# Transformer layer with attention, pooled features and product-key expert lookup

A Trainium2 kernel in raw Bass, and a series of changes to it. Each change is traced through the code, then its result is given.

The last part of the kernel runs two loops of 128 slabs, one slab per expert block. In the first loop PE forms the h products, ACT applies `Gelu` and SP stores the result in `gel_dram`, while one-hot tables become gates in `g_dram`; DVE also runs the top-k quarters and the dots of the two sparse tiles on rows that Pool gathers into a ring of six. In the second loop `weigh` multiplies the reloaded gelu rows by the gates into two slots of `Aw`, ACT and DVE split each slab into `Ah` and `Al`, PE accumulates the product with the split `v`, and the sparse items go on beside it. Each engine works in program order, and counting semaphores such as `a_mul`, `a_hi`, `a_lo`, `item_ok` and `row_in` order the engines against each other.

## The inputs

The reference program's inputs, by name, type and shape:

~~~text
x_prompt: float32 [1, 512, 1024]
x_sample: float32 [1, 256, 1024]
norm1_g: float32 [1, 1024]
w_in: float32 [1, 1024, 1280]
pool_w: float32 [1, 4, 128, 128]
pool_scale: float32 [1, 512]
q_norm_g: float32 [1, 64]
k_norm_g: float32 [1, 64]
w_out: float32 [1, 1024, 1024]
norm2_g: float32 [1, 1024]
peer_wq: float32 [1, 1024, 2048]
peer_subkeys: float32 [1, 8, 2, 128, 128]
peer_u: float32 [1, 16384, 1024]
peer_v: float32 [1, 16384, 1024]
~~~

## The kernel

This version passes the check below. Parts that the changes do not touch are left out, as marked.

~~~python
import numpy as np
from contextlib import ExitStack
import concourse.bass as bass
from concourse import mybir
P = 128
D = 1024
KD = D // P
SEQ_TILES = ((0, 4), (4, 2))
TT = 6
TOK = TT * P
HALF = TOK // 2
WC = 256
N_WIN, N_WOUT, HEADS = 5, 4, 8
N_W = N_WIN + N_WOUT + HEADS
QK = 640
K_COL, V_COL, POOL_COL = 512, 640, 768
ZW = 1280
NK = 128
TOPK = 16
EPS = 1e-6
LOWEST = -3.4028234663852886e38
GRID_W, ROPE_HALF, ROPE_THETA = 64, 32, 10000.0
WINDOWS = (2, 4, 8, 16)
DT = 4
NDEN, NSPA = DT * P, (TT - DT) * P
BLK = 32
NBLK = NDEN // BLK
SG = 4
NG_DEN = NDEN // SG
CH = 8
RING = 6
DOTS = 2 * NK
SBUF0 = 16512
ITEMS = 2 * DOTS
def group_slab(g):
    return 5 + g * 116 // NG_DEN
def topk_slab(q):
    return q * 90 // NK
def dots_by(e):
    return min(e + 1, 90) + 3 * max(e - 89, 0)
def items_by(e):
    return min(ITEMS, dots_by(NK - 1) + (ITEMS - dots_by(NK - 1)) * (e + 1) // 125)
GELU_LATE = min(e for e in range(NK) if items_by(e) >= DOTS) + 2
class Steps:
    def __init__(self, eng, sem):
        self.eng, self.sem, self.n = eng, sem, 0
    def did(self, instruction):
        instruction.then_inc(self.sem, 1)
        self.n += 1
        return self.n
    def settle(self):
        self.eng.wait_ge(self.sem, self.n)
    def step(self, instruction):
        self.did(instruction)
        self.settle()
    def rewind(self):
        self.settle()
        self.eng.sem_inc(self.sem, -self.n)
        self.n = 0
def build(nc, io):
    F32, F32R, U32 = mybir.dt.float32, mybir.dt.float32r, mybir.dt.uint32
    ALU, ACT, AX = mybir.AluOpType, mybir.ActivationFunctionType, mybir.AxisListType
    ds = bass.ds
    ctx = ExitStack()
    with ctx:
        def sb(name, words, dt=F32):
            return ctx.enter_context(nc.sbuf_tensor(name, [P, words], dt))
        def sem(name):
            return ctx.enter_context(nc.semaphore(name))
        def at(name, word, words, dt=F32):
            return nc.alloc_sbuf_tensor_at(name, [P, words], dt, offset=SBUF0 + 4 * word)
        FTh_ = at("feat_hi", 0, 6144, F32R)
        FTl_ = at("feat_lo", 6144, 6144, F32R)
# ... lines 74 to 76 left out
        A_ = at("arena_a", 24576, 17664)
        B_ = at("arena_b", 42240, 5760)
        KV_ = at("keys_values", 48000, 3840, F32R)
# ... lines 80 to 85 left out
        SP_ = at("sparse", 48000, 3840)
# ... lines 87 to 93 left out
        ps = ctx.enter_context(nc.psum_tensor("ps", [P, 8, 512], F32))
# ... lines 95 to 133 left out
        def yt(t):
            return y[:, t, :] if t < DT else SP_[:, (t - DT) * D:(t - DT + 1) * D]
# ... lines 136 to 163 left out
        CV = view(B_, 2944, HEADS, TOPK)
        IDX = view(B_, 3072, 2, P)
        CE = view(B_, 3328, HEADS, TOPK)
# ... lines 167 to 202 left out
        u_in = [sem(f"u_in{i}") for i in range(3)]
        u_hi, u_lo, h_mm, gelu_ok = (sem(n) for n in ("u_hi", "u_lo", "h_mm", "gelu_ok"))
        gel_out = [sem(f"gel_out{i}") for i in range(3)]
        s_load = [sem(f"s_load{i}") for i in range(2)]
        s_read, oh2_ok, oh1_ok, ohg_ok, g_mm, g_ev = (
            sem(n) for n in ("s_read", "oh2_ok", "oh1_ok", "ohg_ok", "g_mm", "g_ev"))
        g_out = [sem(f"g_out{i}") for i in range(2)]
        ce_ok, ce_exp, gate_ok, gts_ok, par_tr, par_ev = (
            sem(n) for n in ("ce_ok", "ce_exp", "gate_ok", "gts_ok", "par_tr", "par_ev"))
        ids_ok = [sem(f"ids_ok{i}") for i in range(2)]
        row_in = [sem(f"row_in{i}") for i in range(RING)]
        item_ok, hid_gelu = sem("item_ok"), sem("hid_gelu")
        v_in = [sem(f"v_in{i}") for i in range(4)]
        gel_in = [sem(f"gel_in{i}") for i in range(4)]
        G_in = [sem(f"G_in{i}") for i in range(2)]
        a_mul, a_hi, a_lo, v_hi, v_lo, a_mm, acc_done, acc_ev, done = (
            sem(n) for n in ("a_mul", "a_hi", "a_lo", "v_hi", "v_lo", "a_mm", "acc_done", "acc_ev", "done"))
        dve_step, zero_v = sem("dve_step"), sem("zero_v")
        score_tiles = (4, 5, 0, 1, 2, 3)
        spilled = {1: 0, 2: 1, 3: 2, 5: 3}
        topk_tiles = (1, 2, 3, 5)
        softmax_tiles = (0, 4, 1, 2, 3, 5)
        softmax_step = {t: topk_slab(32 * i + 31) + 1 for i, t in enumerate(topk_tiles)}
        softmax_step[0] = softmax_step[4] = -1
        flip_slab = {t: softmax_step[t] + 3 for t in range(DT)}
        def groups_in(e):
            return [g for g in range(NG_DEN) if group_slab(g) == e]
        def quarters_in(e):
            return [q for q in range(NK) if topk_slab(q) == e]
        x_tiles = [io["x_prompt"][0, P * t:P * t + P, :] for t in range(4)] + \
                  [io["x_sample"][0, P * t:P * t + P, :] for t in range(2)]
        out_tiles = [io["y_prompt"][0, P * t:P * t + P, :] for t in range(4)] + \
                    [io["y_sample"][0, P * t:P * t + P, :] for t in range(2)]
        smalls = [(ident[:, :], io["ident"]), (iota[:, :], io["iota"]),
                  (poolw[:, :], io["pool_w"]), (gqk, io["gqk"].partition_broadcast(P)),
                  (B_[:, 5376:5760], io["rope"])]
        s_dram, gel_dram, g_dram, y_dram = io["s_dram"], io["gel_dram"], io["g_dram"], io["y_dram"]
        units = [(q, hh, t + i) for q, (t0, n) in enumerate(SEQ_TILES) for t in range(0, n, 2)
                 for hh in range(2) for i in range(2)]
        NG = len(units) // 2
        NU = len(units)
        def pe_split_product(out, lh, ll, rh, rl, first, last):
            nc.tensor.matmul(out, lh, rh, start=first, stop=False)
            nc.tensor.matmul(out, lh, rl, start=False, stop=False)
            return nc.tensor.matmul(out, ll, rh, start=False, stop=last)
        block = ctx.enter_context(nc.Block())
        @block.sync
        def _(sp):
            def load_xt(k):
                sp.dma_start(xst[:, k, :], io["xT"][:, k, :]).then_inc(xt_in[k], 16)
            def load_w(n, slot):
                sp.dma_start(Wr[:, slot, :, :], io["w_all"][ds(n, 1), :, :, :].squeeze(0)).then_inc(w_in[slot], 16)
# ... lines 255 to 281 left out
            def load_u(e):
                sp.dma_start(ur[e % 3], io["uT"][e]).then_inc(u_in[e % 3], 16)
            sp.wait_ge(y_ev, 6 + 24)
            load_u(0)
            def load_scores(i):
                t, h = topk_tiles[i // 8], i % 8
                sp.dma_start(s_in[:, i % 2, :, :], s_dram[h, :, spilled[t], :].rearrange("p (a b) -> p a b", a=2)
                             ).then_inc(s_load[i % 2], 16)
            for h in range(HEADS):
                if h + 11 < N_W:
                    sp.wait_ge(w_lo, h + 10)
                    load_w(h + 11, (h + 11) % 2)
                if h == 6:
                    sp.wait_ge(w_lo, 16)
                    load_u(1)
                    load_u(2)
                sp.wait_ge(s_ev, 6 * h + 6)
                sp.dma_start(s_dram[h], s_sb[:, h % 2, :, :]).then_inc(s_out[h % 2], 16)
            sp.wait_ge(s_out[0], 16 * 4)
            load_scores(0)
            sp.wait_ge(s_out[1], 16 * 4)
            load_scores(1)
            for e in range(3):
                sp.wait_ge(u_lo, e + 1)
                load_u(e + 3)
            def store_g(b, piece):
                sp.dma_start(g_dram[b, :, 32 * piece:32 * piece + 32, :],
                             Gst[:, b % 2, 32 * piece:32 * piece + 32, :]).then_inc(g_out[b % 2], 16)
            def load_v(e):
                sp.dma_start(vr[:, e % 4, :], io["v"][e]).then_inc(v_in[e % 4], 16)
            def load_gel(e):
                sp.dma_start(gel2[:, e % 4, :], gel_dram[e]).then_inc(gel_in[e % 4], 16)
            def load_gates(c, piece):
                b0 = 4 * piece
                sp.dma_start(G2[c % 2][:, b0:b0 + 4, :, :],
                             g_dram[b0:b0 + 4, :, CH * c:CH * c + CH, :].rearrange("b p e t -> p b e t")
                             ).then_inc(G_in[c % 2], 16)
            v_first = group_slab(8 * NBLK - 9) + 6
            for e in range(NK):
                for q in quarters_in(e - 1):
                    i = q // 4
                    if q % 4 == 0 and i + 2 < 32:
                        sp.wait_ge(s_read, i + 1)
                        load_scores(i + 2)
                for b in range(NBLK):
                    for piece in range(4):
                        if e == group_slab(8 * b + 7) + 1 + (piece if b < NBLK - 1 else 0):
                            sp.wait_ge(g_ev, 8 * b + 8)
                            store_g(b, piece)
                if v_first <= e < v_first + 4:
                    if e == v_first:
                        sp.wait_ge(g_out[0], 16 * 4 * (NBLK // 2))
                    load_v(e - v_first)
                if e == v_first + 4:
                    sp.wait_ge(g_mm, NG_DEN)
                    for x in range(4):
                        load_gel(x)
                if e == v_first + 5:
                    sp.wait_ge(g_out[1], 16 * 4 * (NBLK // 2))
                    sp.wait_ge(gts_ok, 2)
                    for piece in range(4):
                        load_gates(0, piece)
                sp.wait_ge(gelu_ok, e + 1)
                sp.dma_start(gel_dram[e], gel[:, e % 3, :]).then_inc(gel_out[e % 3], 16)
                if e + 6 < NK:
                    sp.wait_ge(u_lo, e + 4)
                    load_u(e + 6)
            for x in range(3):
# ... lines 350 to 356 left out
            for x in range(2):
                sp.wait_ge(a_mul, x + 1)
                load_gel(x + 4)
            for e in range(NK):
                if e + 6 < NK:
                    sp.wait_ge(a_mul, e + 3)
                    load_gel(e + 6)
                if e + 7 < NK:
# ... lines 365 to 368 left out
                if e == CH + 1:
                    for t in range(DT):
                        sp.dma_start(yf[:, t, :], y_dram[t]).then_inc(y_in, 16)
            for s in range(2):
                sp.wait_ge(item_ok, ITEMS - 1 + s)
                sp.dma_start(out_tiles[DT + s], yt(DT + s)).then_inc(done, 16)
            for t in range(DT):
                sp.wait_ge(acc_ev, 2 * t + 2)
# ... lines 377 to 379 left out
        def _(act):
            act.sem_inc(exp_ok, 3)
            act.sem_inc(z_ev, 6)
            def w_split_hi(n):
                act.wait_ge(w_in[n % 2], 16 * (n // 2 + 1))
                if 2 <= n < 2 + N_WIN:
                    act.wait_ge(z_mm, 6 * (n - 1))
                elif n >= 2:
                    act.wait_ge(y_mm, 6 * (n - 1 - N_WIN))
                nc.scalar.activation(Wh[:, n % 2, :, :], Wr[:, n % 2, :, :], ACT.Copy).then_inc(w_hi, 1)
# ... lines 390 to 404 left out
            def z_out(c):
                for t in range(TT):
                    if c == 3 and t == 1:
                        act.wait_ge(var10, 1)
                        nc.scalar.activation(rs10, tmp10, ACT.Sqrt).then_inc(root10, 1)
                    act.wait_ge(z_mm, 6 * c + t + 1)
                    nc.scalar.activation(z[:, t, c * WC:(c + 1) * WC], ps[:, t, 0:WC], ACT.Copy,
                                         scale=rs1[:, t:t + 1]).then_inc(z_ev, 1)
# ... lines 413 to 416 left out
            def pooled_out(gi):
                for q, (t0, n) in enumerate(SEQ_TILES):
                    act.wait_ge(pool_mm, 2 * gi + q + 1)
                    if gi >= 2:
                        act.wait_ge(mix_mm, 2 * (gi - 2) + q + 1)
                    nc.scalar.activation(pooled[:, gi % 2, t0 * P:(t0 + n) * P], ps[:, q, 0:n * P],
                                         ACT.Copy).then_inc(pool_ev, 1)
            def mix_out(gi):
                for q, (t0, n) in enumerate(SEQ_TILES):
                    act.wait_ge(mix_mm, 2 * gi + q + 1)
                    nc.scalar.activation(FTh[:, 4 + gi, t0 * P:(t0 + n) * P], ps[:, 2 + q, 0:n * P], ACT.Copy,
                                         scale=pool_scale[:, gi:gi + 1]).then_inc(mix_hi, 1)
# ... lines 429 to 435 left out
            def take_pair(j):
                nc.scalar.activation(qTh, qT_all[:, ds(j, 1), :].squeeze(1), ACT.Copy).then_inc(q_hi, 1)
# ... lines 438 to 447 left out
            def pt_out(j, u):
                n = SEQ_TILES[units[u][0]][1]
                if u % 2 == 0:
                    act.wait_ge(pv_mm, j * NG + (u // 2 + 1))
                act.wait_ge(p_tr, j * NU + (u + 5))
                nc.scalar.activation(PTh[:, u // 2 % 2, 0:n, (u % 2) * P:(u % 2 + 1) * P],
                                     ps[:, 3 + u % 3, 0:n * P].rearrange("p (a b) -> p a b", a=n),
                                     ACT.Copy).then_inc(pt_hi, 1)
            def o_out(j, q):
                t0, n = SEQ_TILES[q]
                act.wait_ge(pv_mm, j * NG + (2 * q + 6))
                nc.scalar.activation(FTh[:, ds(j, 1), t0 * P:(t0 + n) * P].squeeze(1), ps[:, 6 + q, 0:n * P],
                                     ACT.Copy).then_inc(o_hi, 1)
# ... lines 461 to 486 left out
            for t in range(TT):
# ... lines 488 to 490 left out
                nc.scalar.activation(ps[:, 6:8, :], yt(t).rearrange("p (a b) -> p a b", a=2), ACT.Square,
                                     accum_out=ss2[:, t:t + 1]).then_inc(sq2, 1)
            act.dma_start(y_dram.rearrange("t p d -> p t d"), y[:, 0:DT, :]).then_inc(y_out, 16)
            act.wait_ge(var2, 1)
            nc.scalar.activation(rs2, tmp6, ACT.Sqrt).then_inc(root2, 1)
# ... lines 496 to 505 left out
            def q_out(h, n):
                act.wait_ge(qp_mm, 4 * h + n + 1)
                dst = qpT[:, h % 2, n % 2, :]
                nc.scalar.activation(dst[:, NDEN:TOK] if n < 2 else dst[:, 0:NDEN],
                                     ps[:, n, 0:NSPA if n < 2 else NDEN], ACT.Copy).then_inc(qp_ev, 1)
            def score_out(h, i):
                t, b = score_tiles[i], 4 + (6 * h + i) % 4
                act.wait_ge(s_mm, 6 * h + i + 1)
                if i == 1 and h >= 2:
                    act.wait_ge(s_out[h % 2], 16 * (h // 2))
                dst = s_sb[:, h % 2, spilled[t], :] if t in spilled else s_early[:, h, t // 4, :]
                nc.scalar.activation(dst, ps[:, b, 0:256], ACT.Copy).then_inc(s_ev, 1)
            def u_split_hi(e):
                act.wait_ge(u_in[e % 3], 16 * (e // 3 + 1))
                nc.scalar.activation(uh[e % 3], ur[e % 3], ACT.Copy).then_inc(u_hi, 1)
# ... lines 521 to 560 left out
            def gates_out(g):
                b = g // 8
                act.wait_ge(g_mm, g + 1)
                if g % 8 == 0 and b >= 2:
                    act.wait_ge(g_out[b % 2], 64 * (b // 2))
                nc.scalar.activation(Gst[:, b % 2, :, (g % 8) * SG:(g % 8 + 1) * SG], G_ps[g % 2],
                                     ACT.Copy).then_inc(g_ev, 1)
            def exp_of(t):
                act.wait_ge(ce_ok, softmax_tiles.index(t) + 1)
                e = gts[:, t - DT, :, :] if t >= DT else CE
                nc.scalar.activation(e, e, ACT.Exp).then_inc(ce_exp, 1)
            def v_split_hi(e):
                act.wait_ge(v_in[e % 4], 16 * (e // 4 + 1))
                nc.scalar.activation(vh[:, e % 4, :], vr[:, e % 4, :], ACT.Copy).then_inc(v_hi, 1)
            def a_split_hi(e):
                act.wait_ge(a_mul, e + 1)
                nc.scalar.activation(Ah[:, e % 2, :], Aw[:, e % 2, :], ACT.Copy).then_inc(a_hi, 1)
            for e in range(NK):
                act.wait_ge(h_mm, e + 1)
                if e >= 3:
                    act.wait_ge(gel_out[e % 3], 16 * (e // 3))
                nc.scalar.activation(gel[:, e % 3, :], ps[:, e % 4, :], ACT.Gelu).then_inc(gelu_ok, 1)
                if e + 3 < NK:
                    u_split_hi(e + 3)
                for g in groups_in(e):
                    gates_out(g)
                for g in groups_in(e + 2):
                    gated_one_hots(g)
                for t in softmax_tiles:
                    if max(softmax_step[t], 0) == e:
                        exp_of(t)
                if 124 <= e < 127:
                    if e == 124:
                        act.wait_ge(g_out[1], 64 * (NBLK // 2))
                    v_split_hi(e - 124)
            a_split_hi(0)
            def gelu_hid(chunk):
                act.wait_ge(item_ok, DOTS if chunk else 192)
                h_ = hid[:, 1, 64:P] if chunk else SP_[:, 2560:2752]
                nc.scalar.activation(h_, h_, ACT.Gelu).then_inc(hid_gelu, 1)
            for e in range(NK):
                if e >= 1:
                    act.wait_ge(a_mm, e)
                if e + 1 < NK:
                    a_split_hi(e + 1)
                if e + 3 < NK:
                    v_split_hi(e + 3)
                if e == 2:
                    gelu_hid(0)
                if e == GELU_LATE:
                    gelu_hid(1)
        @block.gpsimd
        def _(pool):
            for v in (Vh, Vl):
                nc.gpsimd.memset(v.bitcast(F32), 0.0).then_inc(zero_v, 1)
            steps = Steps(pool, rope_step)
            for t in range(TT):
                pool.wait_ge(zn_ok, t + 1)
                src = zn[:, t % 2, :].rearrange("p (g a i) -> p g a i", a=2, i=16)
                dst = qkr[:, t, :].rearrange("p (g a i) -> p g a i", a=2, i=16)
# ... lines 621 to 624 left out
                def part(v, a):
                    return v[:, :, a, :].rearrange("p (h g) i -> p h g i", g=2)
                for first, second, op, o in ((c, s, ALU.subtract, 0), (s, c, ALU.add, 1)):
                    steps.did(nc.gpsimd.tensor_tensor(ta, part(src, 0), first, ALU.mult))
                    steps.step(nc.gpsimd.tensor_tensor(tb, part(src, 1), second, ALU.mult))
                    ins = nc.gpsimd.tensor_tensor(part(dst, o), ta, tb, op)
                    if o == 0:
                        steps.step(ins)
                    else:
                        ins.then_inc(rope_ok, 1)
                        pool.wait_ge(rope_ok, t + 1)
            def scale(j):
                for u, (q, hh, t) in enumerate(units):
                    n = SEQ_TILES[q][1]
                    pool.wait_ge(sum_inv, j * NU + (u + 1))
                    nc.gpsimd.tensor_tensor(Pb[:, u % 4, 0:n * P], Pb[:, u % 4, 0:n * P],
                                            rrec[:, u:u + 1].to_broadcast([P, n * P]), ALU.mult).then_inc(p_ok, 1)
            with pool.Fori(0, 4) as j:
                scale(j)
            pool.wait_ge(xn_tr, 8)
            pool.wait_ge(g2_in, 16)
            for s in range(2):
                nc.gpsimd.tensor_tensor(xg[:, s, :], xg[:, s, :], g2r, ALU.mult).then_inc(xg_ok, 1)
            v_rows = io["v"].rearrange("a b d -> (a b) d")
            def gather(n):
                m = n % DOTS
                if n < DOTS:
                    s, j = m // P, m % P
                    if j % TOPK == 0:
                        pool.wait_ge(ids_ok[s], j // TOPK + 1)
                else:
                    s, j = m % 2, m // 2
                if n >= RING:
                    pool.wait_ge(item_ok, n - RING + 1)
                nc.gpsimd.indirect_dma_start(
                    out=ring[n % RING], out_offset=None, in_=io["u_rows"] if n < DOTS else v_rows,
                    in_offset=bass.IndirectOffsetOnAxis(ap=eidx[:, s, j:j + 1], axis=0)).then_inc(row_in[n % RING], 16)
            def weigh(e):
                pool.wait_ge(gel_in[e % 4], 16 * (e // 4 + 1))
                if e % CH == 0:
                    pool.wait_ge(G_in[e // CH % 2], 64 * (e // CH // 2 + 1))
                if e >= 2:
                    pool.wait_ge(a_lo, e - 1)
                else:
                    pool.wait_ge(u_lo, NK)
                nc.gpsimd.tensor_tensor(
                    Aw[:, e % 2, :].rearrange("p (b t) -> p b t", t=BLK),
                    gel2[:, e % 4, :].rearrange("p (b t) -> p b t", t=BLK),
                    G2[e // CH % 2][:, :, e % CH, :], ALU.mult).then_inc(a_mul, 1)
            pool.wait_ge(qp_mm, 4 * HEADS)
            before_v = dots_by(NK - 1)
            for n in range(before_v + 2):
                gather(n)
            weigh(0)
            weigh(1)
            sent = before_v + 2
            for e in range(NK):
                if e + 2 < NK:
                    weigh(e + 2)
                while sent < min(ITEMS, items_by(e) + 3):
                    gather(sent)
                    sent += 1
        @block.vector
        def _(dve):
            dve.sem_inc(o_lo, 2)
            dve.sem_inc(pt_lo, 3)
            dve.sem_inc(y_ev, 6)
            tt, ts = nc.vector.tensor_tensor, nc.vector.tensor_scalar
            steps = Steps(dve, dve_step)
            def w_split_lo(n):
                dve.wait_ge(w_hi, n + 1)
                tt(Wl[:, n % 2, :, :], Wr[:, n % 2, :, :], Wh[:, n % 2, :, :].bitcast(F32),
                   ALU.subtract).then_inc(w_lo, 1)
            def newton(r, root, a, tmp, ok):
                dve.wait_ge(root, 1)
                steps.step(nc.vector.reciprocal(r, r))
                steps.step(tt(tmp[1], r, r, ALU.mult))
                steps.step(tt(tmp[1], tmp[1], a, ALU.mult))
                steps.step(ts(tmp[1], tmp[1], -0.5, 1.5, ALU.mult, ALU.add))
                return tt(r, r, tmp[1], ALU.mult)
            w_split_lo(0)
            for k in range(KD):
                dve.wait_ge(ft_hi, k + 1)
                nc.vector.scalar_tensor_tensor(FTl[:, k, :], xst[:, k, :], g1[:, k:k + 1],
                                               FTh[:, k, :].bitcast(F32), ALU.mult, ALU.subtract).then_inc(ft_lo, 1)
            w_split_lo(1)
            dve.wait_ge(sq1, TT)
            ts(tmp6, ss1, 1.0 / D, EPS, ALU.mult, ALU.add).then_inc(var1, 1)
            newton(rs1, root1, tmp6, (None, ss1), None).then_inc(rstd1_ok, 1)
            for n in range(2, 4):
                w_split_lo(n)
            dve.wait_ge(small_in, 16 * len(smalls))
            for t in range(TT):
                dve.wait_ge(z_ev, 6 + 12 + t + 1)
                steps.step(tt(zn[:, 0, :], z[:, t, 0:QK], z[:, t, 0:QK], ALU.mult))
                steps.step(nc.vector.tensor_reduce(ss10[:, 10 * t:10 * t + 10],
                                                   zn[:, 0, :].rearrange("p (h d) -> p h d", d=64), AX.X, ALU.add))
            ts(tmp10, ss10, 1.0 / 64, EPS, ALU.mult, ALU.add).then_inc(var10, 1)
            w_split_lo(4)
            steps.step(newton(rs10, root10, tmp10, (None, ss10), None))
            rq = rs10.rearrange("p (t h) -> p t h", h=10)
            steps.step(ts(rq[:, :, 0:8], rq[:, :, 0:8], 0.125, None, ALU.mult))
            for t in range(TT):
                if t >= 2:
                    dve.wait_ge(rope_ok, t - 1)
                steps.step(tt(zn[:, t % 2, :].rearrange("p (h d) -> p h d", d=64),
                              z[:, t, 0:QK].rearrange("p (h d) -> p h d", d=64),
                              rs10[:, 10 * t:10 * t + 10].unsqueeze(2).to_broadcast([P, 10, 64]), ALU.mult))
                tt(zn[:, t % 2, :], zn[:, t % 2, :], gqk, ALU.mult).then_inc(zn_ok, 1)
            w_split_lo(5)
            def mix_rest(gi):
                for q, (t0, n) in enumerate(SEQ_TILES):
                    dve.wait_ge(mix_hi, 2 * gi + q + 1)
                    nc.vector.scalar_tensor_tensor(
                        FTl[:, 4 + gi, t0 * P:(t0 + n) * P], ps[:, 2 + q, 0:n * P], pool_scale[:, gi:gi + 1],
                        FTh[:, 4 + gi, t0 * P:(t0 + n) * P].bitcast(F32), ALU.mult, ALU.subtract).then_inc(mix_lo, 1)
            for gi in range(3):
                mix_rest(gi)
# ... lines 743 to 750 left out
            def row_max(j, u):
                n = SEQ_TILES[units[u][0]][1]
                dve.wait_ge(qk_mm, j * NU + (u + 1))
                nc.vector.tensor_reduce(nmax[:, u:u + 1], ps[:, u % 3, 0:n * P], AX.X, ALU.max,
                                        negate=True).then_inc(max_ok, 1)
            def pt_rest(j, u):
                n = SEQ_TILES[units[u][0]][1]
                g, cols = u // 2 % 2, slice((u % 2) * P, (u % 2 + 1) * P)
                dve.wait_ge(pt_hi, j * NU + (u + 1))
                tt(PTl[:, g, 0:n, cols], ps[:, 3 + u % 3, 0:n * P].rearrange("p (a b) -> p a b", a=n),
                   PTh[:, g, 0:n, cols].bitcast(F32), ALU.subtract).then_inc(pt_lo, 1)
            def o_rest(j, q):
                t0, n = SEQ_TILES[q]
                dve.wait_ge(o_hi, j * 2 + (q + 1))
                tt(FTl[:, ds(j, 1), t0 * P:(t0 + n) * P].squeeze(1), ps[:, 6 + q, 0:n * P],
                   FTh[:, ds(j, 1), t0 * P:(t0 + n) * P].squeeze(1).bitcast(F32), ALU.subtract).then_inc(o_lo, 1)
            def pair(j, first=False):
                dve.wait_ge(q_hi, j + 1)
                tt(qTl, qT_all[:, ds(j, 1), :].squeeze(1), qTh.bitcast(F32), ALU.subtract).then_inc(q_lo, 1)
                row_max(j, 0)
                for u in range(NU):
# ... lines 772 to 790 left out
            for c in range(N_WOUT):
                for t in range(TT):
                    dve.wait_ge(y_mm, 6 * c + t + 1)
                    cols = slice(c * WC, (c + 1) * WC)
                    tt(yt(t)[:, cols], yt(t)[:, cols], ps[:, t, 0:WC], ALU.add).then_inc(y_ev, 1)
                if c < 3:
                    w_split_lo(7 + c)
            dve.wait_ge(sq2, TT)
            ts(tmp6, ss2, 1.0 / D, EPS, ALU.mult, ALU.add).then_inc(var2, 1)
            newton(rs2, root2, tmp6, (None, ss2), None).then_inc(rstd2_ok, 1)
            for t in (5, 1, 3):
                dve.wait_ge(rstd2_ok, 1)
                ts(xs[:, t, :], yt(t), rs2[:, t:t + 1], None, ALU.mult).then_inc(xs_dve, 1)
            for i in range(16):
                k, n = i % 8, NSPA if i < 8 else NDEN
                hi, lo = (FSh, FSl) if i < 8 else (FDh, FDl)
                dve.wait_ge(xn_hi, i + 1)
                nc.vector.scalar_tensor_tensor(lo[:, k, :], ps[:, 4 + i % 4, 0:n], g2[:, k:k + 1],
                                               hi[:, k, :].bitcast(F32), ALU.mult, ALU.subtract).then_inc(xn_lo, 1)
            w_split_lo(10)
            def topk_0(s):
# ... lines 812 to 830 left out
            def topk_2(cv):
                steps.settle()
                steps.did(nc.vector.max_index(ci_u[:, 0:8], cvh[:, 0:8], comb))
                steps.did(nc.vector.match_replace(comb_cut, cvh[:, 0:8], comb, LOWEST))
                steps.settle()
                steps.step(nc.vector.max(cvh[:, 8:16], comb_cut))
                steps.did(nc.vector.max_index(ci_u[:, 8:16], cvh[:, 8:16], comb_cut))
                steps.did(nc.vector.tensor_copy(cv, cvh))
# ... lines 839 to 848 left out
            def found(t, h):
                cols = slice(h * TOPK, (h + 1) * TOPK)
                return (CV[:, h, :], IDX[:, :, cols]) if t < DT else (cvs[:, t - DT, h, :], idxs[:, t - DT, :, cols])
            def expert_ids(t, h):
                s, cols = t - DT, slice(h * TOPK, (h + 1) * TOPK)
                steps.settle()
                nc.vector.scalar_tensor_tensor(eidx[:, s, cols], idxs[:, s, 0, cols], float(NK), idxs[:, s, 1, cols],
                                               ALU.mult, ALU.add).then_inc(ids_ok[s], 1)
            def topk_now(t, h):
                dve.wait_ge(s_ev, 6 * h + (1 if t == DT else 3))
                topk_0(s_early[:, h, t // 4, :].rearrange("p (a b) -> p a b", a=2))
                topk_1()
                topk_2(found(t, h)[0])
                topk_3(found(t, h)[1])
                if t >= DT:
                    expert_ids(t, h)
            def u_split_lo(e):
                dve.wait_ge(u_hi, e + 1)
                tt(ul[e % 3], ur[e % 3], uh[e % 3].bitcast(F32), ALU.subtract).then_inc(u_lo, 1)
            for h in range(HEADS):
                if h == 7:
# ... lines 870 to 880 left out
            def softmax_first(t):
                src, e = (cvs[:, t - DT, :, :], gts[:, t - DT, :, :]) if t >= DT else (CV, CE)
                if 1 <= t < DT:
                    dve.wait_ge(par_tr, t)
                tt(e, src, src[:, :, 0:1].to_broadcast([P, HEADS, TOPK]), ALU.subtract).then_inc(ce_ok, 1)
            def softmax_rest(t):
                e = gts[:, t - DT, :, :] if t >= DT else CE
                dve.wait_ge(ce_exp, softmax_tiles.index(t) + 1)
                steps.step(nc.vector.tensor_reduce(ssum8, e, AX.X, ALU.add))
                steps.step(nc.vector.reciprocal(srec8, ssum8))
                tt(e, e, srec8.unsqueeze(2).to_broadcast([P, HEADS, TOPK]), ALU.mult
                   ).then_inc(gts_ok if t >= DT else gate_ok, 1)
            def one_hots(g):
                t = g // 32
                dve.wait_ge(par_ev, t + 1)
                if g >= 4:
                    dve.wait_ge(g_mm, g - 3)
                c = (g % 32) * SG
                tt(oh_2[:, g % 4, :, :], iota[:, :].unsqueeze(1).to_broadcast([P, SG, P]),
                   par[:, t % 2, 1, c:c + SG].unsqueeze(2).to_broadcast([P, SG, P]), ALU.is_equal
                   ).then_inc(oh2_ok, 1)
            def take_params(t):
                dve.wait_ge(par_tr, t + 1)
                if t >= 2:
                    dve.wait_ge(ohg_ok, 32 * (t - 1))
                nc.vector.tensor_copy(par[:, t % 2, :, :],
                                      ps[:, 6, 0:384].rearrange("p (a b) -> p a b", a=3)).then_inc(par_ev, 1)
            def quarter(q):
# ... lines 909 to 918 left out
                else:
                    if h == 0 and t < DT:
                        dve.wait_ge(par_tr, t)
                    topk_3(found(t, h)[1])
                    if t >= DT:
                        expert_ids(t, h)
            def dot(n):
                s, j = n // P, n % P
                dve.wait_ge(row_in[n % RING], 16 * (n // RING + 1))
                nc.vector.scalar_tensor_tensor(ring[n % RING], ring[n % RING], 1.0, xg[:, s, :], ALU.mult, ALU.mult,
                                               accum_out=hid[:, s, j:j + 1]).then_inc(item_ok, 1)
            def weighted_add(n):
                s, j = n % 2, (n - DOTS) // 2
                dve.wait_ge(row_in[n % RING], 16 * (n // RING + 1))
                if n >= DOTS + 2:
                    dve.wait_ge(item_ok, n - 1)
                nc.vector.scalar_tensor_tensor(yt(DT + s), ring[n % RING], hid[:, s, j:j + 1], yt(DT + s),
                                               ALU.mult, ALU.add).then_inc(item_ok, 1)
            def weights_of(chunk):
                dve.wait_ge(gts_ok, 2)
                dve.wait_ge(hid_gelu, chunk + 1)
                flat = SP_[:, 2304 + 192:2560] if chunk else SP_[:, 2304:2304 + 192]
                h_ = SP_[:, 2560 + 192:2816] if chunk else SP_[:, 2560:2560 + 192]
                steps.step(tt(h_, h_, flat, ALU.mult))
            def v_split_lo(e):
                dve.wait_ge(v_hi, e + 1)
                tt(vl[e % 4], vr[:, e % 4, :], vh[:, e % 4, :].bitcast(F32), ALU.subtract).then_inc(v_lo, 1)
            def a_split_lo(e):
                dve.wait_ge(a_hi, e + 1)
                tt(Al[:, e % 2, :], Aw[:, e % 2, :], Ah[:, e % 2, :].bitcast(F32), ALU.subtract).then_inc(a_lo, 1)
            softmax_first(0)
            softmax_first(4)
            dve.wait_ge(xg_ok, 2)
            n = 0
            for e in range(NK):
                if e + 3 < NK:
                    u_split_lo(e + 3)
                for g in groups_in(e + 2):
                    one_hots(g)
                for t in softmax_tiles:
                    if softmax_step[t] == e:
                        softmax_first(t)
                    if t < DT and flip_slab[t] == e:
                        take_params(t)
                if 124 <= e < 127:
                    if e == 124:
                        dve.wait_ge(g_mm, NG_DEN)
                    v_split_lo(e - 124)
                for q in quarters_in(e):
                    quarter(q)
                    if n < dots_by(e):
                        dot(n)
                        n += 1
                while n < dots_by(e):
                    dot(n)
                    n += 1
                for t in softmax_tiles:
                    if max(softmax_step[t], 0) == e:
                        softmax_rest(t)
            a_split_lo(0)
            for e in range(NK):
                if e + 1 < NK:
                    a_split_lo(e + 1)
                if e == GELU_LATE + 3:
                    weights_of(1)
                for k in range(n, items_by(e)):
                    if k < DOTS:
                        dot(k)
                    else:
                        if k == DOTS:
                            weights_of(0)
                        weighted_add(k)
                    if k == n and e + 3 < NK:
                        v_split_lo(e + 3)
                n = items_by(e)
            dve.wait_ge(y_in, 16 * DT)
            for i in range(2 * DT):
                t, cols = i // 2, slice((i % 2) * 512, (i % 2 + 1) * 512)
                dve.wait_ge(acc_done, i + 1)
                tt(yf[:, t, cols], yf[:, t, cols], ps[:, (i + 4) % 8, :], ALU.add).then_inc(acc_ev, 1)
        @block.tensor
        def _(pe):
# ... lines 1001 to 1034 left out
            def group_map(gi):
                for q, (t0, n) in enumerate(SEQ_TILES):
                    pe.wait_ge(pool_ev, 2 * gi + q + 1)
                    if gi:
                        pe.wait_ge(mix_lo, 2 * (gi - 1) + q + 1)
                    mm(ps[:, 2 + q, 0:n * P], poolw[:, gi * P:(gi + 1) * P],
                       pooled[:, gi % 2, t0 * P:(t0 + n) * P], start=True, stop=True).then_inc(mix_mm, 1)
# ... lines 1042 to 1069 left out
            def scores(j, u):
                q, hh, t = units[u]
                t0, n = SEQ_TILES[q]
                rows, cols = slice(64 * hh, 64 * hh + 64), slice((t0 + t) * P, (t0 + t + 1) * P)
                keys = slice(t0 * P, (t0 + n) * P)
                pe.wait_ge(exp_ok, j * NU + (u + 1))
                pe_split_product(ps[:, u % 3, 0:n * P], qTh[rows, cols], qTl[rows, cols], kTh[rows, keys],
                                 kTl[rows, keys], True, True).then_inc(qk_mm, 1)
            def flip(j, u):
                n = SEQ_TILES[units[u][0]][1]
                pe.wait_ge(p_ok, j * NU + (u + 1))
                pe.wait_ge(pt_lo, j * NU + (u + 1))
                for s in range(n):
                    last = nc.tensor.transpose(ps[:, 3 + u % 3, s * P:(s + 1) * P],
                                               Pb[:, u % 4, s * P:(s + 1) * P], ident[:, :])
                last.then_inc(p_tr, 1)
# ... lines 1086 to 1141 left out
            def key_scores(h, i):
                t, n = score_tiles[i], 6 * h + i
                if n >= 4:
                    pe.wait_ge(s_ev, n - 3)
                for p in range(2):
                    last = mm(ps[:, 4 + n % 4, p * P:(p + 1) * P], qpT[:, h % 2, p, t * P:(t + 1) * P],
                              skT[:, 2 * h + p, :], start=True, stop=True)
                last.then_inc(s_mm, 1)
            for h in range(HEADS):
                ws = (9 + h) % 2
                pe.wait_ge(w_lo, h + 10)
                for n in range(4):
# ... lines 1154 to 1167 left out
                    if n == 2:
                        pe.wait_ge(qp_ev, 4 * h + 2)
                        for i in range(2):
                            key_scores(h, i)
            pe.wait_ge(qp_ev, 4 * HEADS)
            for i in range(2, 6):
                key_scores(7, i)
# ... lines 1175 to 1183 left out
            def flip_params(t):
                if t == 0:
                    pe.wait_ge(s_ev, 6 * HEADS)
                else:
                    pe.wait_ge(par_ev, t)
                pe.wait_ge(gate_ok, t + 1)
                for n in range(2):
                    nc.tensor.transpose(ps[:, 6, n * P:(n + 1) * P], IDX[:, n, :], ident[:, :])
                nc.tensor.transpose(ps[:, 6, 2 * P:3 * P], B_[:, 3328:3456], ident[:, :]).then_inc(par_tr, 1)
            for e in range(NK):
                pe.wait_ge(u_lo, e + 1)
                if e >= 4:
                    pe.wait_ge(gelu_ok, e - 3)
# ... lines 1197 to 1206 left out
                for g in groups_in(e)[1:]:
                    gate_table(g)
            pe.wait_ge(g_ev, NG_DEN)
            pe.wait_ge(par_ev, DT)
            for e in range(NK):
                pe.wait_ge(a_lo, e + 1)
                pe.wait_ge(v_lo, e + 1)
                for i in range(2 * DT):
# ... lines 1215 to 1224 left out
def tables():
# ... lines 1226 to 1241 left out
    return dict(ident=np.eye(P, dtype=f), iota=np.tile(np.arange(P, dtype=f), (P, 1)),
                rope=np.ascontiguousarray(rope), band=band)
def kernel(**inputs):
# ... lines 1245 to 1255 left out
    data = dict(
        x_prompt=a["x_prompt"], x_sample=a["x_sample"],
        xT=x.T.reshape(KD, P, TOK).transpose(1, 0, 2),
        vecs=np.concatenate([a["norm1_g"][0].reshape(8, P).T, a["norm2_g"][0].reshape(8, P).T,
                             a["pool_scale"][0].reshape(4, P).T], 1),
        gqk=np.concatenate([np.tile(a["q_norm_g"][0], 8), np.tile(a["k_norm_g"][0], 2)]),
        pool_w=a["pool_w"][0].transpose(1, 0, 2).reshape(P, 4 * P),
        w_all=w_all.reshape(KD, P, N_W, WC).transpose(2, 1, 0, 3),
        skT=a["peer_subkeys"][0].transpose(3, 0, 1, 2).reshape(P, 16, P),
        uT=a["peer_u"][0].reshape(NK, P, KD, P).transpose(0, 3, 2, 1),
        u_rows=a["peer_u"][0], g2_row=a["norm2_g"][0],
        v=a["peer_v"][0].reshape(NK, P, D),
        **tables(),
    )
    data = {k: np.ascontiguousarray(v) for k, v in data.items()}
    nc = bacc.Bacc("TRN2", target_bir_lowering=False, num_devices=1)
    f32 = mybir.dt.float32
    io = {k: nc.dram_tensor("in_" + k, v.shape, f32, kind="ExternalInput").ap() for k, v in data.items()}
    scratch = dict(s_dram=(HEADS, P, 4, 256), g_dram=(NBLK, P, NK, BLK), gel_dram=(NK, P, NDEN), y_dram=(DT, P, D))
    io.update({k: nc.dram_tensor(k, s, f32, kind="Internal").ap() for k, s in scratch.items()})
    outs = dict(y_prompt=(1, 512, D), y_sample=(1, 256, D))
    io.update({k: nc.dram_tensor(k, s, f32, kind="ExternalOutput").ap() for k, s in outs.items()})
    build(nc, io)
    r = run(nc, [{"in_" + k: v for k, v in data.items()}], core_ids=[0])
    return tuple(r.results[0][k] for k in outs)
~~~

## The check

Each version is built for the chip and then run in the instruction-level simulator with its race detector on. The run must end, and the outputs must be finite and agree with the reference within bounds. A version can fail by a data race (a PSUM bank conflict among them), a semaphore race, a deadlock, NaN or inf, wrong values, a read of memory that it has not written, or a refusal by the build. The simulator fills memory that was never written with NaN and refuses most reads of bytes that still belong to an earlier tile.

## Change 1, to the kernel above

~~~diff
--- before.py
+++ after.py
@@ -37,7 +37,7 @@
 def topk_slab(q):
     return q * 90 // NK
 def dots_by(e):
-    return min(e + 1, 90) + 3 * max(e - 89, 0)
+    return 4 * min(e + 1, 90) // 3 + 13 * max(e - 89, 0) // 4
 def items_by(e):
     return min(ITEMS, dots_by(NK - 1) + (ITEMS - dots_by(NK - 1)) * (e + 1) // 125)
 GELU_LATE = min(e for e in range(NK) if items_by(e) >= DOTS) + 2
~~~

The change raises the number of dots that `dots_by` places in the slabs of the first loop, and so moves `before_v`, `items_by` and `GELU_LATE`. Two things are to be checked: whether `expert_ids` has raised `ids_ok[1]` before DVE waits on any row that `gather` fetches with it, and whether both `gelu_hid` calls follow the dots they read and precede the `weights_of` calls that need them.

`topk_slab(127)` is 127 * 90 // 128 = 89, so every quarter, and with it every `expert_ids` call of tile 5, is issued by DVE slab 89. The new `dots_by` gives 120 at slab 89, 126 at 91 and 129 at 92. `dot(128)`, the first with `s` equal to 1, therefore stands in slab 92. Even if Pool parked in `gather(128)` on `ids_ok[1]`, dots 0 to 127 use gathers in front of it, so DVE would reach the raising quarters.

`dots_by(127)` is 243, `items_by(5)` 255 and `items_by(6)` 258, so `GELU_LATE` is 8. `gelu_hid(0)` in ACT slab 2 needs `item_ok` 192, which the first loop supplies. `weights_of(0)` comes in DVE slab 6, behind `a_split_lo(7)`, whose `a_hi` 8 ACT raises in its slab 6, after `gelu_hid(0)`. `gelu_hid(1)` in ACT slab 8 needs `item_ok` 256, given by `dot(255)` in DVE slab 6. `weights_of(1)` waits in slab 11, and its columns are first used by item 385. Every slab through 124 has at least two items, so each `v_split_lo(e + 3)` is issued.

Verdict: it passes the check.

Result: the version passed the check.

## Change 2, on top of change 1

~~~diff
--- before.py
+++ after.py
@@ -33,7 +33,7 @@
 SBUF0 = 16512
 ITEMS = 2 * DOTS
 def group_slab(g):
-    return 5 + g * 116 // NG_DEN
+    return 7 + g * 108 // NG_DEN
 def topk_slab(q):
     return q * 90 // NK
 def dots_by(e):
@@ -224,7 +224,7 @@
         softmax_tiles = (0, 4, 1, 2, 3, 5)
         softmax_step = {t: topk_slab(32 * i + 31) + 1 for i, t in enumerate(topk_tiles)}
         softmax_step[0] = softmax_step[4] = -1
-        flip_slab = {t: softmax_step[t] + 3 for t in range(DT)}
+        flip_slab = {t: softmax_step[t] + 3 if t else 4 for t in range(DT)}
         def groups_in(e):
             return [g for g in range(NG_DEN) if group_slab(g) == e]
         def quarters_in(e):
@@ -305,8 +305,10 @@
                 sp.wait_ge(u_lo, e + 1)
                 load_u(e + 3)
             def store_g(b, piece):
-                sp.dma_start(g_dram[b, :, 32 * piece:32 * piece + 32, :],
-                             Gst[:, b % 2, 32 * piece:32 * piece + 32, :]).then_inc(g_out[b % 2], 16)
+                c0 = 4 * piece
+                sp.dma_start(g_dram[c0:c0 + 4, :, b, :].rearrange("c p x -> p c x"),
+                             Gst[:, b % 2, CH * c0:CH * (c0 + 4), :].rearrange("p (c e) t -> p c (e t)", c=4)
+                             ).then_inc(g_out[b % 2], 16)
             def load_v(e):
                 sp.dma_start(vr[:, e % 4, :], io["v"][e]).then_inc(v_in[e % 4], 16)
             def load_gel(e):
@@ -314,7 +316,7 @@
             def load_gates(c, piece):
                 b0 = 4 * piece
                 sp.dma_start(G2[c % 2][:, b0:b0 + 4, :, :],
-                             g_dram[b0:b0 + 4, :, CH * c:CH * c + CH, :].rearrange("b p e t -> p b e t")
+                             g_dram[c, :, b0:b0 + 4, :].rearrange("p b (e t) -> p b e t", e=CH)
                              ).then_inc(G_in[c % 2], 16)
             v_first = group_slab(8 * NBLK - 9) + 6
             for e in range(NK):
@@ -593,7 +595,8 @@
                     if e == 124:
                         act.wait_ge(g_out[1], 64 * (NBLK // 2))
                     v_split_hi(e - 124)
-            a_split_hi(0)
+                if e == 126:
+                    a_split_hi(0)
             def gelu_hid(chunk):
                 act.wait_ge(item_ok, DOTS if chunk else 192)
                 h_ = hid[:, 1, 64:P] if chunk else SP_[:, 2560:2752]
@@ -659,28 +662,12 @@
                 nc.gpsimd.indirect_dma_start(
                     out=ring[n % RING], out_offset=None, in_=io["u_rows"] if n < DOTS else v_rows,
                     in_offset=bass.IndirectOffsetOnAxis(ap=eidx[:, s, j:j + 1], axis=0)).then_inc(row_in[n % RING], 16)
-            def weigh(e):
-                pool.wait_ge(gel_in[e % 4], 16 * (e // 4 + 1))
-                if e % CH == 0:
-                    pool.wait_ge(G_in[e // CH % 2], 64 * (e // CH // 2 + 1))
-                if e >= 2:
-                    pool.wait_ge(a_lo, e - 1)
-                else:
-                    pool.wait_ge(u_lo, NK)
-                nc.gpsimd.tensor_tensor(
-                    Aw[:, e % 2, :].rearrange("p (b t) -> p b t", t=BLK),
-                    gel2[:, e % 4, :].rearrange("p (b t) -> p b t", t=BLK),
-                    G2[e // CH % 2][:, :, e % CH, :], ALU.mult).then_inc(a_mul, 1)
             pool.wait_ge(qp_mm, 4 * HEADS)
             before_v = dots_by(NK - 1)
             for n in range(before_v + 2):
                 gather(n)
-            weigh(0)
-            weigh(1)
             sent = before_v + 2
             for e in range(NK):
-                if e + 2 < NK:
-                    weigh(e + 2)
                 while sent < min(ITEMS, items_by(e) + 3):
                     gather(sent)
                     sent += 1
@@ -943,6 +930,13 @@
             def v_split_lo(e):
                 dve.wait_ge(v_hi, e + 1)
                 tt(vl[e % 4], vr[:, e % 4, :], vh[:, e % 4, :].bitcast(F32), ALU.subtract).then_inc(v_lo, 1)
+            def weigh(e):
+                dve.wait_ge(gel_in[e % 4], 16 * (e // 4 + 1))
+                if e % CH == 0:
+                    dve.wait_ge(G_in[e // CH % 2], 64 * (e // CH // 2 + 1))
+                tt(Aw[:, e % 2, :].rearrange("p (b t) -> p b t", t=BLK),
+                   gel2[:, e % 4, :].rearrange("p (b t) -> p b t", t=BLK), G2[e // CH % 2][:, :, e % CH, :],
+                   ALU.mult).then_inc(a_mul, 1)
             def a_split_lo(e):
                 dve.wait_ge(a_hi, e + 1)
                 tt(Al[:, e % 2, :], Aw[:, e % 2, :], Ah[:, e % 2, :].bitcast(F32), ALU.subtract).then_inc(a_lo, 1)
@@ -970,15 +964,21 @@
                         dot(n)
                         n += 1
                 while n < dots_by(e):
+                    if n == dots_by(NK - 3):
+                        weigh(0)
+                        weigh(1)
+                    if n == dots_by(NK - 1) - 3:
+                        a_split_lo(0)
                     dot(n)
                     n += 1
                 for t in softmax_tiles:
                     if max(softmax_step[t], 0) == e:
                         softmax_rest(t)
-            a_split_lo(0)
             for e in range(NK):
                 if e + 1 < NK:
                     a_split_lo(e + 1)
+                if e + 2 < NK:
+                    weigh(e + 2)
                 if e == GELU_LATE + 3:
                     weights_of(1)
                 for k in range(n, items_by(e)):
@@ -1271,7 +1271,7 @@
     nc = bacc.Bacc("TRN2", target_bir_lowering=False, num_devices=1)
     f32 = mybir.dt.float32
     io = {k: nc.dram_tensor("in_" + k, v.shape, f32, kind="ExternalInput").ap() for k, v in data.items()}
-    scratch = dict(s_dram=(HEADS, P, 4, 256), g_dram=(NBLK, P, NK, BLK), gel_dram=(NK, P, NDEN), y_dram=(DT, P, D))
+    scratch = dict(s_dram=(HEADS, P, 4, 256), g_dram=(NK // CH, P, NBLK, CH * BLK), gel_dram=(NK, P, NDEN), y_dram=(DT, P, D))
     io.update({k: nc.dram_tensor(k, s, f32, kind="Internal").ap() for k, s in scratch.items()})
     outs = dict(y_prompt=(1, 512, D), y_sample=(1, 256, D))
     io.update({k: nc.dram_tensor(k, s, f32, kind="ExternalOutput").ap() for k, s in outs.items()})
~~~

The change moves `weigh` from Pool to DVE, runs slab 0's splits earlier, relays `g_dram` by chunk and shifts the group and flip slabs. Two things are to be checked: whether `weigh(e + 2)` is ordered after `a_split_lo(e)` has finished reading the same `Aw` slot, and whether `a_split_hi(0)` in slab 126 writes no bytes of `Ah` that PE's last h product still reads.

`a_split_lo(0)` reads `Aw` slot 0 on DVE before `dot(240)`. In slab 0 of the second loop, `a_split_lo(1)` is followed by `weigh(2)`, which writes slot 2 % 2 = 0. Pool's `weigh` had `pool.wait_ge(a_lo, e - 1)`; DVE's waits on `gel_in` and `G_in` only. `a_split_lo(1)` needs `a_hi` 2, hence `a_mul` 2, hence `weigh(1)`, but DVE issued that before `dot(237)`, in front of `a_split_lo(0)`. The rows of dots 240 to 242 need `item_ok` 235 to 237, which is older still. From `weigh(3)` on, the preceding `weigh` follows the read in question and `a_mul` closes the order; for `weigh(2)` nothing does.

`a_split_hi(0)` stands behind the `Gelu` of slab 126, so `h_mm` is 127 and only product 127, on u slot 1, can still be reading. The fault above does not depend on it.

The Trainium skill, "PSUM — Partial Sum Buffer", calls VectorE's queue strict FIFO, and four DVE instructions lie between read and write, so harm on a chip is unlikely. The detector's rule is broken: `weigh(2)` overwrites `Aw` unsynchronised with that read.

Verdict: it fails with a data race.

Result: the version failed with a data race.

~~~text
RaceCondition: Single-core race (core 0)
WRITE(arena_a_54) without proper synchronization with prior op READ(arena_a_54) which is DVE instruction #1976, but this WRITE is only synchronized with DVE instructions through #1972.
Prior Instruction I-10794 : DVE TensorTensor wait:S[a_hi]>=1 out=[dt.float32r@w_lo_53_set+1024:[[4096, 128], [1, 512]]] in=[dt.float32@arena_a_54_set+12288:[[17664, 128], [1, 512]], dt.float32@w_lo_53_set:[[4096, 128], [1, 512]]] op=AluOpType.subtract  update:S[a_lo]++1
Current Instruction I-10804 : DVE TensorTensor wait:S[gel_in2]>=16 out=[dt.float32@arena_a_54_set+12288:[[17664, 128], [1, 512]]] in=[dt.float32@w_raw_51_set+1024:[[4096, 128], [1, 512]], dt.float32@arena_b_55_set+1600:[[5760, 128], [256, 16], [1, 32]]] op=AluOpType.mult  update:S[a_mul]++1
~~~

## Change 3, on top of change 1

~~~diff
--- before.py
+++ after.py
@@ -33,7 +33,7 @@
 SBUF0 = 16512
 ITEMS = 2 * DOTS
 def group_slab(g):
-    return 5 + g * 116 // NG_DEN
+    return 7 + g * 108 // NG_DEN
 def topk_slab(q):
     return q * 90 // NK
 def dots_by(e):
@@ -224,7 +224,7 @@
         softmax_tiles = (0, 4, 1, 2, 3, 5)
         softmax_step = {t: topk_slab(32 * i + 31) + 1 for i, t in enumerate(topk_tiles)}
         softmax_step[0] = softmax_step[4] = -1
-        flip_slab = {t: softmax_step[t] + 3 for t in range(DT)}
+        flip_slab = {t: softmax_step[t] + 3 if t else 4 for t in range(DT)}
         def groups_in(e):
             return [g for g in range(NG_DEN) if group_slab(g) == e]
         def quarters_in(e):
@@ -305,8 +305,10 @@
                 sp.wait_ge(u_lo, e + 1)
                 load_u(e + 3)
             def store_g(b, piece):
-                sp.dma_start(g_dram[b, :, 32 * piece:32 * piece + 32, :],
-                             Gst[:, b % 2, 32 * piece:32 * piece + 32, :]).then_inc(g_out[b % 2], 16)
+                c0 = 4 * piece
+                sp.dma_start(g_dram[c0:c0 + 4, :, b, :].rearrange("c p x -> p c x"),
+                             Gst[:, b % 2, CH * c0:CH * (c0 + 4), :].rearrange("p (c e) t -> p c (e t)", c=4)
+                             ).then_inc(g_out[b % 2], 16)
             def load_v(e):
                 sp.dma_start(vr[:, e % 4, :], io["v"][e]).then_inc(v_in[e % 4], 16)
             def load_gel(e):
@@ -314,7 +316,7 @@
             def load_gates(c, piece):
                 b0 = 4 * piece
                 sp.dma_start(G2[c % 2][:, b0:b0 + 4, :, :],
-                             g_dram[b0:b0 + 4, :, CH * c:CH * c + CH, :].rearrange("b p e t -> p b e t")
+                             g_dram[c, :, b0:b0 + 4, :].rearrange("p b (e t) -> p b e t", e=CH)
                              ).then_inc(G_in[c % 2], 16)
             v_first = group_slab(8 * NBLK - 9) + 6
             for e in range(NK):
@@ -674,9 +676,10 @@
             pool.wait_ge(qp_mm, 4 * HEADS)
             before_v = dots_by(NK - 1)
             for n in range(before_v + 2):
+                if n == dots_by(NK - 3):
+                    weigh(0)
+                    weigh(1)
                 gather(n)
-            weigh(0)
-            weigh(1)
             sent = before_v + 2
             for e in range(NK):
                 if e + 2 < NK:
@@ -970,12 +973,13 @@
                         dot(n)
                         n += 1
                 while n < dots_by(e):
+                    if n == dots_by(NK - 1) - 3:
+                        a_split_lo(0)
                     dot(n)
                     n += 1
                 for t in softmax_tiles:
                     if max(softmax_step[t], 0) == e:
                         softmax_rest(t)
-            a_split_lo(0)
             for e in range(NK):
                 if e + 1 < NK:
                     a_split_lo(e + 1)
@@ -1271,7 +1275,7 @@
     nc = bacc.Bacc("TRN2", target_bir_lowering=False, num_devices=1)
     f32 = mybir.dt.float32
     io = {k: nc.dram_tensor("in_" + k, v.shape, f32, kind="ExternalInput").ap() for k, v in data.items()}
-    scratch = dict(s_dram=(HEADS, P, 4, 256), g_dram=(NBLK, P, NK, BLK), gel_dram=(NK, P, NDEN), y_dram=(DT, P, D))
+    scratch = dict(s_dram=(HEADS, P, 4, 256), g_dram=(NK // CH, P, NBLK, CH * BLK), gel_dram=(NK, P, NDEN), y_dram=(DT, P, D))
     io.update({k: nc.dram_tensor(k, s, f32, kind="Internal").ap() for k, s in scratch.items()})
     outs = dict(y_prompt=(1, 512, D), y_sample=(1, 256, D))
     io.update({k: nc.dram_tensor(k, s, f32, kind="ExternalOutput").ap() for k, s in outs.items()})
~~~

The change relays `g_dram` by chunk, shifts the group and flip slabs, and moves `weigh(0)`, `weigh(1)` and `a_split_lo(0)` in among the gathers and dots. Two things are to be checked: whether the chain `weigh(0)`, `a_split_hi(0)`, `a_split_lo(0)` waits on no dot queued behind it, and whether the `par_tr` that `quarter` awaits for tile 1 can arrive with `flip_slab[0]` at 4.

`dots_by` is 237, 240 and 243 at slabs 125 to 127. Pool's `weigh(0)` stands before `gather(237)` and needs `u_lo` 128, `gel_in[0]` 16 and `G_in[0]` 64. DVE raises `u_lo` to 128 in slab 124, before `dot(237)`; with `v_first` at 113, SP issues the loads in slabs 117 and 118. `a_split_hi(0)` needs `a_mul` 1 and follows the `Gelu` with `h_mm` 128, for which PE needs `u_lo` 128. So `a_split_lo(0)`, before `dot(240)`, awaits none of dots 240 to 242, and all h products precede it.

`quarter(3)` lies in slab 2. By then DVE has issued `u_split_lo(5)` and, in slab 0, `softmax_rest(0)`. `flip_params(0)` asks for `s_ev` 48 and `gate_ok` 1, and PE enters slab 4 on `u_lo` 5 and `gelu_ok` 1, with no group before slab 7. `par_tr` 1 therefore arrives. `take_params(0)` in slab 4 precedes `one_hots(0)` in slab 5.

Both sides of `g_dram` use the order chunk, partition, block, `(e t)`, and SP awaits 512 on each `g_out` before loading gates.

Verdict: it passes the check.

Result: the version passed the check.
